# A change to a kernel

A Trainium2 kernel in raw Bass. Each change is traced through the code before it is run; then its result is given, and at the end why.

## The inputs

From the reference program:

~~~python
D_MODEL = 1024
BATCH = 1
SEQ = 256
DEPTH = 2
HEAD_DIM = 64
A_HEADS = 6
A_PAIRS = ((128, 1), (512, 4), (2048, 16))
B_HEADS = 4
B_QK_DIM = 32
B_V_DIM = 2 * B_QK_DIM
C_HEADS = 6
C_Q_LORA = 256
C_KV_LORA = 128
C_NOPE = 64
C_ROPE = 32
C_V = 64
ROPE_THETA = 10000.0
MIX_WIDTH = (A_HEADS + B_HEADS + C_HEADS) * HEAD_DIM
A_COLS = 3 * A_HEADS * HEAD_DIM
B_COLS = B_HEADS * (2 * 2 * B_QK_DIM + B_V_DIM)
C_COLS = C_Q_LORA + C_KV_LORA + C_ROPE
IN_COLS = A_COLS + B_COLS + C_COLS
NUM_BUCKETS = 32
MAX_DISTANCE = 2048
BIAS_HEADS = A_HEADS + B_HEADS
FF_DIM = -(-8 * D_MODEL // (3 * 256)) * 256
Q_BLOCK = 128
DEEPNORM_ALPHA = (2 * DEPTH) ** 0.25
DEEPNORM_BETA = (8 * DEPTH) ** -0.25
LN_EPS = 1e-5
LATENT_EPS = 1e-6
SUBLN_EPS = 1e-5
DEPTH_2 = 1
ROPE_DIM = HEAD_DIM // 4
ROPE_THETA_2 = 500000.0
EPS = 1e-6
NEG_INF = -1e30
FORCED_SCORE = 1e6
NSA_HEADS = 8
NSA_KV_HEADS = 2
NSA_GROUP = NSA_HEADS // NSA_KV_HEADS
CMP_LEN = 32
CMP_STRIDE = 16
CMP_HIDDEN = 128
def setup_inputs(seed=0):
    out = dict(first_inputs(seed))
    for name, value in second_inputs(seed + 1).items():
        if name != "x":
            out[name + "_2"] = value
    return out
def setup_inputs(seed=0):
    import zlib
    import numpy as np
    out = dict(_drawn_inputs(seed))
    spreads = {}
    factors = {'q_norm_g': 8.0,
     'kv_norm_g': 6.632,
     'diff_lambda': 3.542,
     'subln_g': 3.78,
     'b_ada_2': 2.835,
     'g_post_mix_2': 3.644,
     'g_pre_ffn_2': 2.976,
     'g_post_ffn_2': 4.039,
     'cmp_pe_2': 3.973,
     'cmp_b1_2': 64.0,
     'cmp_b2_2': 39.838,
     'g_kv_norm_2': 4.821}
    for name, (base, spread) in spreads.items():
        noise = np.random.default_rng([zlib.crc32(name.encode()), seed]).standard_normal(out[name].shape)
        drawn = base * np.exp(spread * noise) if base else spread * noise
        out[name] = __import__('jax').numpy.asarray(drawn.astype(out[name].dtype))
    for name, factor in factors.items():
        out[name] = (out[name] * factor).astype(out[name].dtype)
    return out
~~~

## The kernel

This version passes the check below. Parts that the changes do not touch are left out, as marked.

~~~python
import math
from contextlib import ExitStack
import numpy as np
import concourse.bass as bass
from concourse import mybir
F32 = mybir.dt.float32
F32R = mybir.dt.float32r
ALU = mybir.AluOpType
ACT = mybir.ActivationFunctionType
AX = mybir.AxisListType
P, S, TT, D = 128, 256, 2, 1024
KC = D // P
# ... lines 13 to 16 left out
HD = 64
# ... lines 18 to 20 left out
CQ = NOPE + ROPE
# ... lines 22 to 24 left out
B_Q, B_K, B_V = 1152, 1408, 1664
# ... lines 26 to 34 left out
SLOTW = 2048
NRAW, NW = 3, 3
# ... lines 37 to 56 left out
NCONST = _const_layout()
def constants():
    c = np.zeros((P, NCONST), np.float32)
    def put(name, value):
        a, b = CC[name]
        c[:, a:b] = np.asarray(value, np.float32).reshape(P, b - a)
# ... lines 63 to 95 left out
FVAT = {}
# ... lines 97 to 111 left out
        self.v, self.col, self.group, self.last = v, col, group, last
# ... lines 113 to 135 left out
SUMS_AT = {0: {0: 0, 1: 1, 2: 0}, 1: {0: 0, 1: 1, 2: 0}, 2: {0: 0, 1: 1, 2: 0, 3: 2}}
# ... lines 137 to 232 left out
def last_mixer_order():
# ... lines 234 to 319 left out
    add(("out", 2, 0), ("out", 2, 1), ("wo", 0, 1), ("wo", 1, 1), ("ht", 1, 0), ("ht", 1, 1), ("wh", "wo", 0), ("wl", "wo", 0))
    return out
ORDER = {0: mixer_order(0), 1: mixer_order(1), 2: last_mixer_order()}
def turns(L, n):
    return "act" if L == 2 and n < 16 else alt(n)
def alt(n):
    return "act" if n % 2 == 0 else "dve"
def plan():
    fills, empties = [], []
    def put(key, bank, eng, later=False):
        fills.append((key, bank, eng))
        if not later:
            empties.append(key)
    def turned(name, L, t, eng, later=False):
        for u in range(2):
            put((name, L, t, u), 4 + 2 * t + u, eng, later)
    def product_turned(key, L, name, to, eng):
        banks = YBANK[L] if key == "y" else (0, 1, 2, 3)
        for h in range(2):
            put((key, L, 0, h), banks[h], "dve")
        put((key, L, 1, 0), banks[2], "dve", later=True)
        if name:
            turned(name, to, 0, eng)
        put((key, L, 1, 1), banks[3], "dve", later=True)
        empties.extend((key, L, 1, h) for h in range(2))
        if name == "hT":
            turned(name, to, 1, eng)
    def ffn(L):
        product_turned("y", L, "hT", L, "act" if L == 2 else "dve")
        for i in range(NGU):
            put(("gu", L, i), 4 + i % 4, "dve")
            if L < 2 and i - 2 in ADA_GU:
                empties.append(("ada", ADA_Q[L][ADA_GU[i - 2]]))
            if L < 2 and i in ADA_GU:
                put(("ada", ADA_Q[L][ADA_GU[i]]), 0, "dve", later=True)
        if L < 2:
            put(("ada", ADA_Q[L][4]), 6, "dve")
            put(("ada", ADA_Q[L][5]), 7, "dve")
        product_turned("d", L, "xT" if L < 2 else None, L + 1, "act" if L == 1 else "dve")
    def mixer(L):
        side = [0]
        def aside(key, eng, later=False):
            put(key, 4 + side[0] % 4, eng, later)
# ... lines 363 to 370 stand in the diff
                for v in range(2):
                    for h in range(2):
                        aside(("G", v, h), "act")
# ... lines 374 to 377 left out
            elif stage == "nT":
                put(("nT", a[0]), a[0] - 2, "act")
# ... lines 380 to 385 left out
            elif stage == "cmpS":
                put(("sc",), 4, "dve")
            elif stage == "cmpT":
                put(("cpt",), 5, "act")
            elif stage == "cmpV":
                for t in range(TT):
                    put(("o", L, 3, t), OBANK[L][3] + t, "dve", later=True)
# ... lines 393 to 406 left out
            elif stage == "ukv":
                for t in range(TT):
                    for h in range(2):
                        aside(("ukv", L, t, h), alt(t))
            elif stage == "ab" and a[0] < 3:
                aside(("ab", L, a[0]), alt(a[0]))
            elif stage == "ab":
                put(("ab", L, a[0]), 2 * (a[0] - 3), alt(a[0]))
            elif stage == "ct":
                aside(("ct", L, a[0]), alt(a[0]))
            elif stage == "flip":
                aside(("flip", a[0]), alt(a[0]))
            elif stage == "S":
                put(("s", L, a[0]), 4, "dve")
            elif stage == "T":
                put(("pt", L, a[0]), 5, turns(L, a[0]))
            elif stage == "V" and JOBS[L][a[0]].last:
                g = JOBS[L][a[0]].group
                for t in range(TT):
                    put(("o", L, g, t), OBANK[L][g] + t, "dve", later=True)
            elif stage == "out" and a[1] < TT:
# ... lines 428 to 435 stand in the diff
    return fills, empties
class Units:
    def __init__(self):
        self.full, self.mine, self.bank, self.eng, self.prev = {}, {}, {}, {}, {}
        counts, last = {"act": 0, "dve": 0}, {}
        fills, empties = plan()
        for n, (key, bank, eng) in enumerate(fills):
# ... lines 443 to 446 left out
        for key in empties:
            counts[self.eng[key]] += 1
            self.mine[key] = counts[self.eng[key]]
U = Units()
def stream():
    out = []
    for L in range(3):
# ... lines 454 to 490 left out
class Steps:
# ... lines 492 to 494 left out
    def go(self, ins, sem=None):
        sem = sem or self.own
        self.n[sem.name] = self.n.get(sem.name, 0) + 1
        ins.then_inc(sem, 1)
        self.last = (sem, self.n[sem.name])
        return self.last
    def settle(self):
        self.eng.wait_ge(*self.last)
    def empty(self, ins, key):
        self.emptied_n += 1
        assert U.mine[key] == self.emptied_n and U.eng[key] == self.name, key
        self.go(ins, self.done)
def program(nc, A, out):
    with ExitStack() as ctx:
# ... lines 509 to 512 left out
        ps = ctx.enter_context(nc.psum_tensor("ps", [P, 8, 512], F32))
        bias_dram = nc.dram_tensor("bias_rows", [A_H + B_H, 384], F32, kind="Internal").ap()
        raw = sb("raw", [P, NRAW, SLOTW])
        wh = sb("wh", [P, NW, SLOTW], F32R)
        wl = sb("wl", [P, NW, SLOTW], F32R)
        x = sb("x", [P, TT, D])
        z = sb("z", [P, TT, D])
        xh = sb("xh", [P, KC, S], F32R)
        xl = sb("xl", [P, KC, S], F32R)
        bias = sb("bias", [P, A_H + B_H, S])
        lnb = sb("lnb", [P, 2, D])
        scratch = sb("scratch", [P, 2, D])
# ... lines 525 to 558 left out
        cst = sb("cst", [P, NCONST])
# ... lines 560 to 576 left out
        va = sb("va", [P, TT, 4])
        rs = sb("rs", [P, TT, 4])
# ... lines 579 to 609 left out
        full, done_act, done_dve, used = sem("full"), sem("done_act"), sem("done_dve"), sem("used")
        done = {"act": done_act, "dve": done_dve}
        landed = [sem(f"landed{i}") for i in range(NRAW)]
        wh_ready, wl_ready, cols_ready, silu_ready, gated_ready = (
            sem(n) for n in ("wh_ready", "wl_ready", "cols_ready", "silu_ready", "gated_ready"))
        s_cst, s_const, s_vec, s_bias_out, s_bias_in, s_out = (sem(n) for n in ("s_cst", "s_const", "s_vec", "s_bias_out", "s_bias_in", "s_out"))
        s_x = [sem(f"s_x{t}") for t in range(TT)]
# ... lines 617 to 623 left out
        act_step, dve_step, pool_step = sem("act_step"), sem("dve_step"), sem("pool_step")
        events = {}
        def ev(*name):
            if name not in events:
                events[name] = sem("ev_" + "_".join(map(str, name)))
            return events[name]
        def wait_full(eng, key):
            eng.wait_ge(full, U.full[key])
        def wait_done(eng, key):
            eng.wait_ge(done[U.eng[key]], U.mine[key])
# ... lines 634 to 668 left out
        def turned(n):
            s = {0: 0, 1: 2, 2: 4, 3: 6, 4: 12, 7: 8, 8: 10}[n]
            return ut[:, s:s + 2, :], ps[:, U.bank[("nT", n)], :].rearrange("p (c n) -> p c n", c=2)
# ... lines 672 to 681 left out
        block = ctx.enter_context(nc.Block())
        @block.sync
        def _(sp):
            def cols(w, a, n, k=KC):
# ... lines 686 to 694 stand in the diff
                kind, L = item[0], item[1] if len(item) > 1 else 2
                if kind == "win":
                    w = A["w_in"][L] if L < 2 else A["w_in_2"][0]
                    m, h = win_width(L, item[2]), item[3]
                    sp.dma_start(slot(n, 0, 4, m), cols(w[512 * h:512 * h + 512, :], BLOCKS[L][item[2]][0], m)).then_inc(got, 16)
                elif kind in ("wo", "dn"):
                    w = {"wo": (A["w_o"], A["w_out_2"]), "dn": (A["w_down"], A["w_down_2"])}[kind]
                    w = w[0][L] if L < 2 else w[1][0]
                    sp.dma_start(slot(n, 0, 2, D), w[S * item[2]:S * item[2] + S, :].rearrange("(k p) n -> p k n", p=P)).then_inc(got, 16)
                elif kind == "gu":
                    for v in range(2):
                        if L < 2:
                            src = cols(A[("w_gate", "w_up")[v]][L], P * item[2], P)
                        else:
                            src = cols(A["w_gate_up_2"][0], FF * v + P * item[2], P)
                        sp.dma_start(slot(n, 1024 * v, KC, P), src).then_inc(got, 16)
                if item == ("win", 2, 2, 0):
                    wait_full(sp, ("d", 1, 1, 1))
                    for v in range(2):
                        for h in range(2):
                            sp.dma_start(w1[v][:, h, :].rearrange("p (c n) -> p c n", c=8),
                                         A["cmp_w1_2"][0, v][1024 * h:1024 * h + 1024, :].rearrange("(c p) n -> p c n", p=P)).then_inc(s_w1[v], 16)
                    sp.dma_start(w_uk.rearrange("p (h e) -> p h e", h=8), A["w_uk_2"][0].rearrange("h r e -> r h e")).then_inc(s_small, 16)
                    sp.dma_start(w_uv.rearrange("p (h e) -> p h e", h=8), A["w_uv_2"][0].rearrange("h r e -> r h e")).then_inc(s_small, 16)
                    sp.dma_start(w_c2.rearrange("p (v e) -> p v e", v=2), A["cmp_w2_2"][0].rearrange("v r e -> r v e")).then_inc(s_small, 16)
                at_item = item[2] if kind == "gu" else NGU + item[2] if kind == "dn" else None
                if L < 2 and at_item in ADA_LOAD:
                    m = ADA_LOAD[at_item]
                    j = 12 * L + m
                    if m < NADA:
                        wait_full(sp, ("o", L, 2, 1))
                    if j >= NADA:
                        sp.wait_ge(ada_summed, j - NADA + 1)
                    h, w = m % 2, A["w_ada_2"][0]
# ... lines 729 to 737 stand in the diff
            use = [0]
            def fill(ins, key):
                filled[0] += 1
                assert U.full[key] == filled[0], key
                ins.then_inc(full, 1)
            def claim(key):
                if U.prev[key] is not None:
                    wait_done(pe, U.prev[key])
                return U.bank[key]
            def parts(item):
                m = SPLIT[item]
                pe.wait_ge(wl_ready, m + 1)
                return wh[:, m % NW, :], wl[:, m % NW, :]
            def columns_ready(name, L, t, u):
                if U.eng[name, L, t, u] == "dve":
                    wait_done(pe, (name, L, t, u))
                else:
                    pe.wait_ge(cols_ready, COLS[name, L] + 2 * t + u + 1)
# ... lines 756 to 759 left out
            mm = nc.tensor.matmul
            def to_columns(name, L, src, t):
                for u in range(2):
                    key = (name, L, t, u)
                    b = claim(key)
# ... lines 765 to 772 stand in the diff
                o = ps[:, U.bank["win", L, i, t], 0:n]
                xs = slice(t * P, (t + 1) * P)
                if i == 0:
                    columns_ready("xT", L, t, h)
                for k in range(4):
                    mm(o, xh[:, 4 * h + k, xs], a[:, k, :], start=h == k == 0, stop=False)
                    mm(o, xh[:, 4 * h + k, xs], b[:, k, :], start=False, stop=False)
                    ins = mm(o, xl[:, 4 * h + k, xs], a[:, k, :], start=False, stop=h == 1 and k == 3)
# ... lines 781 to 784 left out
            def product_rows(kind, unit, L, sh, sl, nk, ready, after=None, between=None):
                ni = nk // 2
                def part(i, t):
                    a, b = (w.rearrange("p (k n) -> p k n", k=2) for w in parts((kind, L, i)))
                    xs = slice(t * P, (t + 1) * P)
# ... lines 790 to 794 left out
                    for k, x3, w3, h in steps:
                        ins = mm(ps[:, 2 * t + h, :], x3[:, k, xs], w3[:, k % 2, h * 512:(h + 1) * 512],
                                 start=k == 0 and w3 is a and x3 is sh, stop=k == nk - 1 and x3 is sl)
                        if k == nk - 1 and x3 is sl:
                            fill(ins, (unit, L, t, h))
# ... lines 800 to 802 left out
                for t in range(TT):
                    for h in range(2):
                        claim((unit, L, t, h))
# ... lines 806 to 816 left out
            def ada(q):
                b = claim(("ada", q))
                pe.wait_ge(ada_summed, 2 * q + 2)
                for c in range(4):
                    ins = mm(ps[:, b, c:c + 1], adasum[:, q % NSUM, c * P:(c + 1) * P], ones[:, 0:1], start=True, stop=True)
# ... lines 822 to 841 left out
            def next_columns(L, t):
                if L:
                    pe.wait_ge(ev("norm2" if L < 2 else "norm_in", L - 1), t + 1)
                else:
                    pe.wait_ge(s_x[t], 16)
                to_columns("xT", L, z if L == 2 else x, t)
            def mid_columns(L, t):
                pe.wait_ge(ev("norm1", L), t + 1)
# ... lines 850 to 912 left out
            def turn_heads(L, n):
# ... lines 914 to 916 left out
                b = claim(("ab", L, n))
                for c in range(2):
                    s = 2 * n + c
                    col = s * P if s < 6 else B_Q + (s - 6) * P
                    for t in range(TT):
                        o = c * S + t * P
                        ins = nc.tensor.transpose(ps[:, b, o:o + P], proj[:, t, col:col + P], ident)
                fill(ins, ("ab", L, n))
            def turn_latents(L):
                pe.wait_ge(ev("latent", L), 1)
                for n, cs in enumerate(((0, 1), (2,))):
                    b = claim(("c", L, n))
# ... lines 929 to 933 left out
            def latent_queries(L):
                pe.wait_ge(s_lora, 32 * (L + 1))
                wait_done(pe, ("c", L, 0))
                for t in range(TT):
                    for h in range(2):
                        key = ("uq", L, t, h)
                        b = claim(key)
                        for k in range(2):
                            ins = mm(ps[:, b, 0:288], cT[:, k, t * P:(t + 1) * P], lora[:, 576 * k + 288 * h:576 * k + 288 * h + 288], start=k == 0, stop=k == 1)
                        fill(ins, key)
            def latent_keys(L):
                wait_done(pe, ("c", L, 1))
                for t in range(TT):
                    for h in range(2):
                        key = ("ukv", L, t, h)
                        b = claim(key)
                        fill(mm(ps[:, b, 0:384], cT[:, 2, t * P:(t + 1) * P], lora[:, 1152 + 384 * h:1536 + 384 * h], start=True, stop=True), key)
            def turn_latent_heads(L, n):
                pe.wait_ge(ev("latent_q", L), 1)
                pe.wait_ge(ev("latent_k", L), 1)
                b = claim(("ct", L, n))
                for c in range(2):
                    s = 2 * n + c
                    col = s * CQ if s < 6 else 960 + (s - 6) * CQ
                    for t in range(TT):
                        o = c * S + t * P
                        ins = nc.tensor.transpose(ps[0:CQ, b, o:o + P], cbuf[:, t, col:col + CQ], ident)
# ... lines 961 to 966 stand in the diff
                pe.wait_ge(ev("mod"), 1)
                for v in range(2):
                    for h in range(2):
                        b = claim(("G", v, h))
                        for c in range(4):
                            k = 4 * h + c
                            ins = mm(ps[:, b, c * P:(c + 1) * P], aff[:, 2 + v, k:k + 1].broadcast_to([P, P]), ident, start=True, stop=True)
# ... lines 974 to 977 left out
            def turn(n):
                src, col, step = rows_at[n]
# ... lines 980 to 982 left out
                b = claim(("nT", n))
                for c in range(2):
                    for t in range(TT):
                        o = c * S + t * P
                        ins = nc.tensor.transpose(ps[:, b, o:o + P], src[:, t, col + c * step:col + c * step + P], ident)
                fill(ins, ("nT", n))
            def turn_index(n):
                pe.wait_ge(ev("index_rows"), 1)
                b = claim(("idxT", n))
# ... lines 992 to 997 left out
            def index_logits(h):
                wait_done(pe, ("idxT", 2))
                b = claim(("lg", h))
                q = 64 * (h % 2)
                for t in range(TT):
                    ins = mm(ps[:, b, 0:P] if t == 0 else ps[:, b, P:384], ut[q:q + 64, 8 + h // 2, t * P:(t + 1) * P], ut[q:q + 64, 14, 0:(t + 1) * P], start=True, stop=True)
                fill(ins, ("lg", h))
            def turn_compressed():
                pe.wait_ge(ev("ckv_rows"), 1)
                b = claim(("ckvT",))
# ... lines 1008 to 1053 left out
            def turn_compressed_probs():
                pe.wait_ge(ev("cmp_probs"), 1)
                b = claim(("cpt",))
# ... lines 1057 to 1059 left out
            def compressed_values():
                wait_done(pe, ("cpt",))
                pe.wait_ge(ev("vblk"), 1)
                for t in range(TT):
                    b = claim(("o", 2, 3, t))
                    fill(mm(ps[:, b, :], cpT[:, t * P:(t + 1) * P], vblk.rearrange("p h d -> p (h d)"), start=True, stop=True), ("o", 2, 3, t))
            def turn_outputs(L, g, t):
# ... lines 1067 to 1073 left out
                b = claim(("ht", L, g, t))
# ... lines 1075 to 1077 left out
            def heads_part(L, ks, t):
                i = ks[0] // 2
                a, b = (w.rearrange("p (k n) -> p k n", k=2) for w in parts(("wo", L, i)))
                xs = slice(t * P, (t + 1) * P)
                steps = [(k, x3, w3, h) for k in ks for x3, w3 in ((xh, a), (xh, b), (xl, a)) for h in range(2)]
# ... lines 1083 to 1088 left out
                if ks[0] == 0:
                    for h in range(2):
                        claim(("y", L, t, h))
                for k, x3, w3, h in steps:
                    ins = mm(ps[:, U.bank["y", L, t, h], :], x3[:, k, xs], w3[:, k % 2, h * 512:(h + 1) * 512],
                             start=k == 0 and w3 is a and x3 is xh, stop=k == KC - 1 and x3 is xl)
                    if k == KC - 1 and x3 is xl:
                        fill(ins, ("y", L, t, h))
                        if (t, h) == (1, 0):
                            mid_columns(L, 0)
                return ins
            def mixer(L):
# ... lines 1101 to 1107 stand in the diff
                    elif stage == "idxT":
                        turn_index(*a)
                    elif stage == "lg":
                        index_logits(*a)
# ... lines 1112 to 1160 left out
                for i in (1, 2):
                    leave(heads_part(L, (2 * i, 2 * i + 1), 1), ("wo", L, i))
                heads_part(L, (6, 7), 1)
                mid_columns(L, 1)
# ... lines 1165 to 1171 stand in the diff
            if name == "xT":
                return aff[:, 0, c:c + 1], modv[:, c:c + 1]
            return aff[:, 1, c:c + 1], modv[:, 24 + c:25 + c]
        def feed(split, item, kind):
            m = SPLIT[item] + NW
            if m < len(SPLITS) and SPLITS[m][0] in kind:
                split(SPLITS[m])
        def start(split, kind, L, a=0, b=NW):
            m = SPLIT[(kind, L, 0, 0) if kind == "win" else (kind, L, 0)]
            for k in SPLITS[m + a:m + b]:
                split(k)
        @block.scalar
        def _(act):
            me = Steps(act, act_step, done_act, "act")
            activation = nc.scalar.activation
            def copy(dst, src, key):
                wait_full(act, key)
                me.empty(activation(dst, src, ACT.Copy), key)
            def split(item):
# ... lines 1191 to 1195 left out
                me.go(activation(wh[:, m % NW, 0:n], raw[:, ITEM[item] % NRAW, 0:n], ACT.Copy), wh_ready)
            def columns(name, L, t):
                if name == "xT" and L == 2:
                    act.wait_ge(ev("mod"), 1)
                for u in range(2):
                    key = (name, L, t, u)
                    wait_full(act, key)
                    b = U.bank[key]
                    if U.eng[key] == "dve":
                        me.go(activation(xh[:, 4 * u:4 * u + 4, t * P:(t + 1) * P], ps[:, b, :].rearrange("p (c n) -> p c n", c=4), ACT.Copy), ev("upper"))
                        continue
                    for c in range(4):
                        g, s = affine(name, 4 * u + c)
                        ins = activation(vcols[:, 2 * t + u, c * P:(c + 1) * P], ps[:, b, c * P:(c + 1) * P], ACT.Identity, bias=s, scale=g)
                    me.empty(ins, key)
            def exponents(L, k):
                j = JOBS[L][k]
                wait_done(act, ("s", L, k))
                for t in range(TT):
                    a, e = score_cols(j, t)
                    ins = activation(probs[:, k % 4, a:e], probs[:, k % 4, a:e], ACT.Exp, bias=nmx[:, k % 4, t:t + 1],
                                     accum_out=sums[:, SUMS_AT[L][j.group], t, j.col:j.col + 1])
# ... lines 1218 to 1247 left out
            def gain_rows():
                act.wait_ge(ev("resid", 1, 2), 2)
# ... lines 1250 to 1262 left out
            def mixer(L):
                for stage, *a in ORDER[L]:
# ... lines 1265 to 1276 left out
                    elif stage == "ckvT":
                        key, g = ("ckvT",), FVAT["g_kv_norm_2"]
                        wait_full(act, key)
                        me.empty(activation(cT[:, 0, :], ps[:, U.bank[key], 0:S], ACT.Copy, scale=fv[:, g:g + 1]), key)
# ... lines 1281 to 1283 left out
                    elif stage == "nT" and a[0] == 6:
                        wait_full(act, ("nT", 6))
                        me.empty(shifted(activation, 6, ACT.Copy), ("nT", 6))
                    elif stage == "nT" and U.eng["nT", a[0]] == "act":
# ... lines 1288 to 1290 left out
                        copy(*turned(a[0]), ("nT", a[0]))
# ... lines 1292 to 1311 left out
                    elif stage == "ab" and alt(a[0]) == "act":
                        key = ("ab", L, a[0])
                        copy(ut[:, 2 * a[0]:2 * a[0] + 2, :], ps[:, U.bank[key], :].rearrange("p (c n) -> p c n", c=2), key)
                    elif stage == "ct" and alt(a[0]) == "act":
                        key = ("ct", L, a[0])
                        copy(ut[0:CQ, 10 + 2 * a[0]:12 + 2 * a[0], :], ps[0:CQ, U.bank[key], :].rearrange("p (c n) -> p c n", c=2), key)
                    elif stage == "flip" and alt(a[0]) == "act":
# ... lines 1319 to 1321 left out
                        exponents(L, *a)
                    elif stage == "T":
                        turned_probs(L, *a)
# ... lines 1325 to 1337 stand in the diff
                    key = ("gu", L, i)
                    wait_full(act, key)
                    me.go(activation(gsilu[:, i % 4, :], ps[:, U.bank[key], 0:S], ACT.Silu), silu_ready)
                for i in range(FC // 2 - NW):
                    feed(split, ("dn", L, i), "dn")
            def to_gates(L):
                for t in range(TT):
                    if L == 2:
                        squares(L, "y", t)
                    if t == 0:
                        start(split, "gu", L, 0, 1)
# ... lines 1349 to 1369 stand in the diff
                gates(L)
                to_win(L + 1)
            L = 2
# ... lines 1373 to 1375 left out
            for t in range(TT):
                squares(L, "d", t)
        @block.vector
        def _(dve):
            me = Steps(dve, dve_step, done_dve, "dve")
            V = nc.vector
            def copy(dst, src, key):
                wait_full(dve, key)
                me.empty(V.tensor_copy(dst, src), key)
            def split(item):
                m = SPLIT[item]
                dve.wait_ge(wh_ready, m + 1)
                n = split_width(item)
                me.go(V.tensor_tensor(wl[:, m % NW, 0:n], raw[:, ITEM[item] % NRAW, 0:n], wh[:, m % NW, 0:n].bitcast(F32), ALU.subtract), wl_ready)
            uppers = [0]
            def columns(name, L, t):
                for u in range(2):
                    key = (name, L, t, u)
                    a, b = (w[:, 4 * u:4 * u + 4, t * P:(t + 1) * P] for w in (xh, xl))
                    if U.eng[key] == "dve":
                        uppers[0] += 1
                        dve.wait_ge(ev("upper"), uppers[0])
                        src = ps[:, U.bank[key], :].rearrange("p (c n) -> p c n", c=4)
                        me.empty(V.tensor_tensor(b, src, a.bitcast(F32), ALU.subtract), key)
                        continue
                    wait_done(dve, key)
                    v = vcols[:, 2 * t + u, :].rearrange("p (c n) -> p c n", c=4)
                    me.go(V.tensor_copy(a, v))
                    me.settle()
                    me.go(V.tensor_tensor(b, v, a.bitcast(F32), ALU.subtract), cols_ready)
            def norm_stats(L, unit, ln, t):
                for h in range(2):
                    key = (unit, L, t, h)
                    wait_full(dve, key)
                    xs = x[:, t, 512 * h:512 * h + 512]
                    me.empty(V.scalar_tensor_tensor(out=xs, in0=xs, scalar=ALPHA, in1=ps[:, U.bank[key], :], op0=ALU.mult, op1=ALU.add), key)
                    me.settle()
                    me.go(V.bn_stats(st[:, t, h, :], xs))
# ... lines 1414 to 1416 left out
                me.go(V.tensor_scalar(va[:, t, 0:1], mv[:, t, 1:2], 1e-5, None, ALU.add), ev("var", ln, L))
# ... lines 1418 to 1444 left out
            def ffn(L):
                for i in range(NGU):
                    feed(split, ("gu", L, i), ("gu", "dn"))
# ... lines 1448 to 1450 left out
                    me.empty(V.tensor_tensor(g, gsilu[:, i % 4, :], ps[:, U.bank[key], S:2 * S], ALU.mult), key)
# ... lines 1452 to 1463 left out
                for i in range(FC // 2 - NW):
                    feed(split, ("dn", L, i), "dn")
# ... lines 1466 to 1472 left out
            def to_gates(L):
                for t in range(TT):
                    if L < 2:
# ... lines 1476 to 1494 stand in the diff
                        if t == 1:
                            start(split, "win", L, 2)
                        norm_rows(L - 1, 2, t)
# ... lines 1498 to 1513 stand in the diff
                r = rec[:, gp, :, 0:n]
                for t in range(TT):
                    wait_full(dve, ("o", L, g, t))
# ... lines 1517 to 1525 left out
                for t in range(TT):
# ... lines 1527 to 1529 left out
                    dst = {"A": (z, 0), "B": (tw, 0), "C": (z, Z_LAT), "slc": (z, 0), "win": (tw, 0), "cmp": (tw, 0), "dsa": (z, 512)}[kind]
                    d = dst[0][:, t, dst[1]:dst[1] + n * HD]
                    me.empty(V.tensor_tensor(d.rearrange("p (h d) -> p h d", d=HD), o, rr, ALU.mult), key)
# ... lines 1533 to 1576 left out
            def masked(L, k):
                j, key = JOBS[L][k], ("s", L, k)
                wait_full(dve, key)
                for t in range(TT):
                    a, e = score_cols(j, t)
                    me.go(V.tensor_tensor_reduce(out=probs[:, k % 4, a:e], in0=ps[:, U.bank[key], a:e], in1=mask_of(j, t), scale=j.scale,
                                                 scalar=-3.4e38, op0=ALU.add, op1=ALU.max, accum_out=mx[:, k % 4, t:t + 1]))
                me.settle()
                me.empty(V.tensor_scalar(nmx[:, k % 4, :], mx[:, k % 4, :], -1.0, None, ALU.mult), key)
# ... lines 1586 to 1603 stand in the diff
                w = [tmp[:, i * TT * n * half:(i + 1) * TT * n * half].rearrange("p (t h d) -> p t h d", t=TT, h=n) for i in range(4)]
                for i, (u, v) in enumerate(((a, cb), (b, sb_), (b, cb), (a, sb_))):
                    me.go(V.tensor_tensor(w[i], u, v, ALU.mult))
                me.settle()
                me.go(V.tensor_tensor(a, w[0], w[1], ALU.subtract))
                return V.tensor_tensor(b, w[2], w[3], ALU.add)
# ... lines 1610 to 1616 stand in the diff
                me.settle()
                me.go(V.tensor_reduce(lamp[:, :, :].rearrange("p a b -> p (a b)"), junk[:, 0:128].rearrange("p (i d) -> p i d", d=32), AX.X, ALU.add), ev("lamsum"))
                for n, cnt in enumerate((N_A, N_B)):
                    wait_full(dve, ("fv", n))
                    me.empty(V.tensor_copy(fv[:, n * N_A:n * N_A + cnt], ps[:, U.bank["fv", n], 0:cnt]), ("fv", n))
# ... lines 1622 to 1626 left out
                me.empty(V.tensor_scalar(brow[:, :], ps[0:A_H + B_H, U.bank["relb",], 0:384], cv("biasscale")[0:A_H + B_H, :], None, ALU.mult), ("relb",))
# ... lines 1628 to 1642 left out
            def latent_sums(L):
                wait_done(dve, ("win", L, 0, 0))
                wait_done(dve, ("win", L, 0, 1))
                for t in range(TT):
                    for i, (a, n) in enumerate(((C_IN, QL), (C_IN + QL, KVL))):
                        v = proj[:, t, a:a + n]
                        me.go(V.tensor_tensor_reduce(out=junk[:, 512 * t + a - C_IN:512 * t + a - C_IN + n], in0=v, in1=v, scale=1.0, scalar=0.0, op0=ALU.mult, op1=ALU.add, accum_out=va[:, t, i:i + 1]))
                me.settle()
                me.go(V.tensor_scalar(va[:, :, 0:1], va[:, :, 0:1], 1.0 / QL, 1e-6, ALU.mult, ALU.add))
                me.go(V.tensor_scalar(va[:, :, 1:2], va[:, :, 1:2], 1.0 / KVL, 1e-6, ALU.mult, ALU.add), ev("var_lat", L))
            def latents(L):
                dve.wait_ge(ev("rstd_lat", L), 1)
                for t in range(TT):
                    for i, (a, n) in enumerate(((0, QL), (QL, KVL))):
                        ins = V.tensor_scalar(z[:, t, Z_LAT + a:Z_LAT + a + n], proj[:, t, C_IN + a:C_IN + a + n], rs[:, t, i:i + 1], None, ALU.mult)
# ... lines 1658 to 1678 left out
            def rope2(col, n, semaphore=None):
                xs = proj[:, :, col:col + n * HD] if n > 1 else proj[:, :, col:col + R2]
                xs = xs.rearrange("p t (h d) -> p t h d", h=n)[:, :, :, 0:R2]
                me.go(rope(xs, c2, s2, junk, n, R2 // 2), semaphore)
# ... lines 1683 to 1800 left out
            def mixer(L):
                pieces = {g: outputs(L, g) for g in range(len(GROUPS[L]))}
                for stage, *a in ORDER[L]:
# ... lines 1804 to 1870 left out
                    elif stage == "ab" and alt(a[0]) == "dve":
                        key = ("ab", L, a[0])
                        copy(ut[:, 2 * a[0]:2 * a[0] + 2, :], ps[:, U.bank[key], :].rearrange("p (c n) -> p c n", c=2), key)
                    elif stage == "ct" and alt(a[0]) == "dve":
                        key = ("ct", L, a[0])
                        copy(ut[0:CQ, 10 + 2 * a[0]:12 + 2 * a[0], :], ps[0:CQ, U.bank[key], :].rearrange("p (c n) -> p c n", c=2), key)
                    elif stage == "flip":
                        key = ("flip", a[0])
                        if alt(a[0]) == "dve":
# ... lines 1880 to 1887 left out
                    elif stage == "out":
                        next(pieces[a[0]], None)
                    elif stage == "subnorm":
# ... lines 1891 to 1897 stand in the diff
                ffn(L)
                if L == 1:
                    a = FVAT["b_ada_2"]
# ... lines 1901 to 1906 left out
                to_win(L + 1)
            L = 2
            mixer(L)
# ... lines 1910 to 1916 stand in the diff
            gp.dma_start(hot[:, :], A["hot"]).then_inc(s_const, 16)
            gp.dma_start(relb[0:32, :], A["rel_bias"]).then_inc(s_const, 16)
            gp.dma_start(relb[32:34, :], A["which"]).then_inc(s_const, 16)
            for rows, names, base in ((rowsA, ROWS_A, 0), (rowsB, ROWS_B, N_A)):
                for n, k in names:
                    at = FVAT[n] - base
                    gp.dma_start(rows[at:at + k, :], A["rows_" + n]).then_inc(s_vec, 16)
            for i in range(2):
                gp.dma_start(rowsA[B2K:B2K + 1, 64 * i:64 * i + 64], A["cmp_b2_2"][0, 0:1, :]).then_inc(s_vec, 16)
            for l in range(DEPTH):
                gp.dma_start(lamin[:, l, :], A["diff_lambda"][l].rearrange("a b -> (a b)").partition_broadcast(P)).then_inc(s_vec, 16)
                gp.dma_start(sg[:, l, :], A["subln_g"][l].partition_broadcast(P)).then_inc(s_vec, 16)
            gp.dma_start(b2v[:, :], A["cmp_b2_2"][0, 1].partition_broadcast(P)).then_inc(s_vec, 16)
# ... lines 1930 to 1934 left out
            def load_affine(name, l):
                for i, s in enumerate("gb"):
                    gp.dma_start(lnb[:, i, :], A[name + "_" + s][l].partition_broadcast(P)).then_inc(s_lnb, 16)
            def power(dst, src, wait, value, signal):
                gp.wait_ge(wait, value)
                n = src.shape[-1]
                h = half[:, 0:n] if len(src.shape) == 2 else half[:, 0:2 * n].rearrange("p (a b) -> p a b", a=2)
                gp.tensor_tensor(dst, src, h, ALU.pow).then_inc(signal, 1)
            def load_lora(L):
                gp.dma_start(lora[:, 0:1152].rearrange("p (k n) -> p k n", k=2), A["w_uq"][L].rearrange("(k p) n -> p k n", p=P)).then_inc(s_lora, 16)
                gp.dma_start(lora[:, 1152:1920], A["w_ukv"][L]).then_inc(s_lora, 16)
# ... lines 1946 to 1950 left out
            for L in range(DEPTH):
                power(rs[:, :, 0:2], va[:, :, 0:2], ev("var_lat", L), 1, ev("rstd_lat", L))
                wait_full(gp, ("ukv", L, 1, 1))
                load_affine("ln1", L)
                power(rb[:, :, :], vb[:, :, :], ev("var_b", L), 1, ev("rstd_b", L))
                for ln in (1, 2):
# ... lines 1957 to 1963 stand in the diff
                            load_affine("ln2", L)
                        else:
                            load_lora(1)
            wait_full(gp, ("d", 1, 1, 1))
            for v in range(2):
                col, n = FVAT["cmp_pe_2"] + 16 * v, 17 + 3 * v
                me.go(gp.tensor_tensor(ut[:, n, 0:32:2], fv[:, col:col + 16], ones[:, 0:16], ALU.mult), ev("pe_columns") if v else None)
            power(rs[:, :, 0:1], va[:, :, 0:1], ev("var_ckv"), 1, ev("rstd_ckv"))
            for t in range(TT):
                power(rs[:, t, 0:1], va[:, t, 0:1], ev("var_y"), t + 1, ev("rstd_y"))
                power(rs[:, t, 1:2], va[:, t, 1:2], ev("var_mid"), t + 1, ev("rstd_mid"))
            for t in range(TT):
                power(rs[:, t, 0:1], va[:, t, 0:1], ev("var_d"), t + 1, ev("rstd_d"))
# ... lines 1977 to 1980 left out
def kernel(**inputs):
# ... lines 1982 to 1987 left out
    arrays["consts"], arrays["hot"], arrays["which"] = constants()
    A = {}
    for name, a in arrays.items():
        A[name] = nc.dram_tensor("in_" + name, a.shape, mybir.dt.from_np(a.dtype), kind="ExternalInput").ap()
    for name, k in ROWS_A + ROWS_B:
        ap = A[name]
        A["rows_" + name] = bass.AP(ap.tensor, 0, [[P, k], [1, P]])
    out = nc.dram_tensor("out", (1, S, D), F32, kind="ExternalOutput").ap()
    program(nc, A, out)
    r = run_bass_kernel_spmd(nc, [{"in_" + n: a for n, a in arrays.items()}], core_ids=[0])
    return r.results[0]["out"]
~~~

## The check

Each version is built for the chip and then run in the instruction-level simulator with its race detector on. The run must end, and the outputs must be finite and agree with the reference within bounds. A version can fail by a data race, a semaphore race, a deadlock, NaN or inf, wrong values, a read of memory that it has not written, or a refusal by the build. The simulator fills memory that was never written with NaN and refuses most reads of bytes that still belong to an earlier tile. The race detector takes semaphore waits and drains, with what follows from them, as order. Queue order serves between TensorE's matmuls and transposes, except in the row-tile case below; on another engine it does not order a compute instruction's write after an earlier compute instruction's read, whatever the distance. It also counts as data races, when nothing orders them, two engines on one PSUM bank and 32-partition quadrant, reads included; two matmuls from different row tiles of one tiling mode into one bank and quadrant; and two Pool instructions in which different Q7 cores both read or both write the same 16 partitions, the cores being counted from each operand's start partition. A wait on an engine's compute instruction covers its earlier compute instructions. Most reads of SBUF or PSUM bytes last written under another tensor's name are refused, padding included.

## Change 1, to the kernel above

~~~diff
--- before.py
+++ after.py
@@ -363,8 +363,8 @@
             side[0] += 1
         for stage, *a in ORDER[L]:
             if stage == "win" and a[1] == 1:
-                put(("win", L, a[0], a[2]), 2 * a[2] + a[0] % 2, alt(a[2]), later=L and a[0] == a[2] == 0)
-            elif stage == "second" and L:
+                put(("win", L, a[0], a[2]), 2 * a[2] + a[0] % 2, alt(a[2]), later=a[0] == a[2] == 0)
+            elif stage == "second":
                 turned("xT", L, 1, "act" if L == 2 else "dve")
                 empties.append(("win", L, 0, 0))
             elif stage == "gains":
@@ -428,8 +428,7 @@
                 empties.append(("o", L, a[0], a[1]))
             elif stage == "ht":
                 put(("ht", L, a[0], a[1]), ({0: 0, 1: 4} if L == 2 else {0: 0, 1: 2, 2: 4})[a[0]] + a[1], "dve")
-    for t in range(TT):
-        turned("xT", 0, t, "dve")
+    turned("xT", 0, 0, "dve")
     for L in range(3):
         mixer(L)
         ffn(L)
@@ -686,9 +685,10 @@
                 return w[:, a:a + n].rearrange("(k p) n -> p k n", p=P)
             def slot(n, a, k, w):
                 return raw[:, n % NRAW, a:a + k * w].rearrange("p (k n) -> p k n", k=k)
-            for t in range(TT):
-                sp.dma_start(x[:, t, :], A["x"][0, t * P:(t + 1) * P, :]).then_inc(s_x[t], 16)
+            sp.dma_start(x[:, 0, :], A["x"][0, 0:P, :]).then_inc(s_x[0], 16)
             for n, item in enumerate(ITEMS):
+                if n == 2:
+                    sp.dma_start(x[:, 1, :], A["x"][0, P:S, :]).then_inc(s_x[1], 16)
                 if n >= NRAW:
                     sp.wait_ge(wl_ready, SPLIT[ITEMS[n - NRAW]] + 1)
                 got = landed[n % NRAW]
@@ -729,9 +729,11 @@
                     sp.dma_start(adaw[:, j % NADA, :].rearrange("p (k n) -> p k n", k=4),
                                  cols(w[512 * h:512 * h + 512, :], 512 * ADA_Q[L][m // 2], 512)).then_inc(ada_landed[j % NADA], 16)
             for t in range(TT):
-                sp.wait_ge(ev("out_rows", t), 1)
-                sp.dma_start(out[0, t * P:(t + 1) * P, :], x[:, t, :]).then_inc(s_out, 16)
-            sp.wait_ge(s_out, 32)
+                for h in range(2):
+                    wait_done(sp, ("d", 2, t, h))
+                    n = slice(512 * h, 512 * h + 512)
+                    sp.dma_start(out[0, t * P:(t + 1) * P, n], x[:, t, n]).then_inc(s_out, 16)
+            sp.wait_ge(s_out, 64)
         @block.tensor
         def _(pe):
             filled = [0]
@@ -765,8 +767,23 @@
                     for c in range(4):
                         ins = nc.tensor.transpose(ps[:, b, c * P:(c + 1) * P], src[:, t, (4 * u + c) * P:(4 * u + c + 1) * P], ident)
                     fill(ins, key)
+            def first_part(n):
+                claim(("win", 0, 0, 0))
+                o = ps[:, U.bank["win", 0, 0, 0], 0:n]
+                a, b = (w[:, 0, 0:4 * n].rearrange("p (k n) -> p k n", k=4) for w in (wh, wl))
+                columns_ready("xT", 0, 0, 0)
+                pe.wait_ge(wh_ready, 1)
+                for xs in (xh, xl):
+                    for k in range(4):
+                        mm(o, xs[:, k, 0:P], a[:, k, :], start=k == 0 and xs is xh, stop=False)
+                pe.wait_ge(wl_ready, 1)
+                for k in range(4):
+                    mm(o, xh[:, k, 0:P], b[:, k, :], start=False, stop=False)
             def win_part(L, i, h, t):
                 n = win_width(L, i)
+                if (L, i, h, t) == (0, 0, 0, 0):
+                    first_part(n)
+                    return
                 a, b = (w[:, 0:4 * n].rearrange("p (k n) -> p k n", k=4) for w in parts(("win", L, i, h)))
                 if h == 0:
                     claim(("win", L, i, t))
@@ -961,6 +978,7 @@
                 fill(ins, ("ct", L, n))
             def flip_bias(n):
                 pe.wait_ge(s_bias_in, 16)
+                pe.wait_ge(s_cst, 32)
                 b = claim(("flip", n))
                 fill(mm(ps[:, b, :], cv("flip"), bias[:, 2 * n:2 * n + 2, :].rearrange("p h n -> p (h n)"), start=True, stop=True), ("flip", n))
             def gain_rows():
@@ -1101,7 +1119,7 @@
                 for stage, *a in ORDER[L]:
                     if stage == "win":
                         win_part(L, *a)
-                    elif stage == "second" and L:
+                    elif stage == "second":
                         next_columns(L, 1)
                     elif stage == "gains":
                         gain_rows()
@@ -1165,7 +1183,6 @@
                 ffn(L)
             pe.wait_ge(s_cst, 16)
             next_columns(0, 0)
-            next_columns(0, 1)
             for L in range(3):
                 mixer(L)
         def affine(name, c):
@@ -1325,13 +1342,18 @@
                     elif stage == "ht":
                         heads_columns(L, *a)
             def squares(L, unit, t):
-                wait_full(act, (unit, L, t, 1))
-                b = U.bank[unit, L, t, 0]
-                zs = z[:, t, :].rearrange("p (a b) -> p a b", a=2)
-                me.go(activation(zs, ps[:, b:b + 2, :], ACT.Square, accum_out=va[:, t, 0:1]), ev("squares", unit))
-            def square_rows(unit, col, wait, value, t):
-                act.wait_ge(wait, value)
-                me.go(activation(z[:, t, :], x[:, t, :], ACT.Square, accum_out=va[:, t, col:col + 1]), ev("squares", unit))
+                for h in range(2):
+                    wait_full(act, (unit, L, t, h))
+                    n = slice(512 * h, 512 * h + 512)
+                    me.go(activation(scratch[:, t, n], ps[:, U.bank[unit, L, t, h], :], ACT.Square, accum_out=va[:, t, 2 * h:2 * h + 1]), ev("squares", unit))
+            def square_rows(unit, t):
+                for h in range(2):
+                    if unit == "mid":
+                        wait_done(act, ("y", 2, t, h))
+                    else:
+                        act.wait_ge(ev("resid", 1, 2), t + 1)
+                    n = slice(512 * h, 512 * h + 512)
+                    me.go(activation(scratch[:, t, n], x[:, t, n], ACT.Square, accum_out=va[:, t, 2 * h + 1:2 * h + 2]), ev("squares", unit))
             def gates(L):
                 for i in range(NGU):
                     feed(split, ("gu", L, i), ("gu", "dn"))
@@ -1349,21 +1371,25 @@
                     else:
                         start(split, "gu", L, 1, 2)
                     if L == 2:
-                        square_rows("mid", 1, ev("mixed"), t + 1, t)
+                        square_rows("mid", t)
                     columns("hT", L, t)
                 start(split, "gu", L, 2)
             def to_win(L):
                 start(split, "win", L, 0, 1)
                 for t in range(TT):
                     if L == 2:
-                        square_rows("in", 0, ev("resid", 1, 2), t + 1, t)
+                        square_rows("in", t)
                     if t == 0:
                         start(split, "win", L, 1, 2)
                     columns("xT", L, t)
                     if t == 0:
                         start(split, "win", L, 2)
-            act.dma_start(cst[:, :], A["consts"]).then_inc(s_cst, 16)
-            to_win(0)
+            act.dma_start(cst[:, 0:P], A["consts"][:, 0:P]).then_inc(s_cst, 16)
+            columns("xT", 0, 0)
+            start(split, "win", 0, 0, 1)
+            act.dma_start(cst[:, P:NCONST], A["consts"][:, P:NCONST]).then_inc(s_cst, 16)
+            start(split, "win", 0, 1)
+            columns("xT", 0, 1)
             for L in range(DEPTH):
                 mixer(L)
                 to_gates(L)
@@ -1476,19 +1502,17 @@
                         norm_stats(L, "y", 1, t)
                         norm_rows(L, 1, t)
                     else:
-                        add_gated(L, "y", 0, t, ev("mixed"))
+                        add_gated(L, "y", 0, t)
                         if t == 0:
                             start(split, "gu", L, 0, 1)
-                        mean_rms(t, "mid", 1, ev("squares", "mid"), t + 1, ev("var_mid"))
+                        mean_rms(t, "mid", 1)
                         dve.wait_ge(ev("rstd_mid"), t + 1)
-                        me.go(V.tensor_scalar(z[:, t, :], x[:, t, :], rs[:, t, 1:2], None, ALU.mult), ev("norm1", L))
+                        me.go(V.tensor_scalar(z[:, t, :], x[:, t, :], rs[:, t, 1:2], D ** 0.5, ALU.mult, ALU.mult), ev("norm1", L))
                     if L < 2 and t == 0:
                         start(split, "gu", L, 0, 1)
                     columns("hT", L, t)
                 start(split, "gu", L, 1)
             def to_win(L):
-                if L == 0:
-                    start(split, "win", L, 0, 1)
                 for t in range(TT):
                     if L:
                         norm_stats(L - 1, "d", 2, t)
@@ -1498,16 +1522,14 @@
                     if L == 2:
                         if t == 0:
                             start(split, "win", L, 0, 1)
-                        mean_rms(t, "in", 0, ev("squares", "in"), t + 1, ev("var_in"))
+                        mean_rms(t, "in", 1)
                         dve.wait_ge(ev("rstd_in"), t + 1)
-                        me.go(V.tensor_scalar(z[:, t, :], x[:, t, :], rs[:, t, 0:1], None, ALU.mult), ev("norm_in", 1))
+                        me.go(V.tensor_scalar(z[:, t, :], x[:, t, :], rs[:, t, 1:2], D ** 0.5, ALU.mult, ALU.mult), ev("norm_in", 1))
                     elif L and t == 0:
                         start(split, "win", L, 0, 1)
                     columns("xT", L, t)
                     if t == 0:
                         start(split, "win", L, 1, 2)
-                if L == 0:
-                    start(split, "win", L, 2)
             def outputs(L, g):
                 gp, n = SUMS_AT[L][g], {0: (6, 8, 6), 1: (6, 8, 6), 2: (8, 8, 8, 8)}[L][g]
                 kind = GROUPS[L][g]
@@ -1586,18 +1608,20 @@
             def turned_probs(L, n):
                 if turns(L, n) == "dve":
                     copy(*pt_views(L, n), ("pt", L, n))
-            def mean_rms(t, unit, col, sem_in, want, out_sem):
-                dve.wait_ge(sem_in, want)
-                me.go(V.tensor_scalar(va[:, t, col:col + 1], va[:, t, col:col + 1], 1.0 / D, 1e-6, ALU.mult, ALU.add), out_sem)
-            def add_gated(L, unit, v, t, signal):
-                mean_rms(t, unit, 0, ev("squares", unit), t + 1, ev("var_" + unit))
+            def mean_rms(t, unit, col):
+                dve.wait_ge(ev("squares", unit), 2 * t + 2)
+                me.go(V.tensor_scalar(va[:, t, col:col + 1], va[:, t, col:col + 1], va[:, t, col + 2:col + 3], D * 1e-6, ALU.add, ALU.add), ev("var_" + unit))
+            def add_gated(L, unit, v, t):
+                for h in range(2):
+                    key, n = (unit, L, t, h), slice(512 * h, 512 * h + 512)
+                    dve.wait_ge(ev("squares", unit), 2 * t + h + 1)
+                    me.go(V.scalar_tensor_tensor(out=z[:, t, n], in0=ps[:, U.bank[key], :], scalar=D ** 0.5, in1=lnb[:, v, n], op0=ALU.mult, op1=ALU.mult))
+                mean_rms(t, unit, 0)
                 dve.wait_ge(ev("rstd_" + unit), t + 1)
+                me.settle()
                 for h in range(2):
-                    key = (unit, L, t, h)
-                    me.empty(V.scalar_tensor_tensor(out=z[:, t, 512 * h:512 * h + 512], in0=ps[:, U.bank[key], :], scalar=rs[:, t, 0:1],
-                                                    in1=lnb[:, v, 512 * h:512 * h + 512], op0=ALU.mult, op1=ALU.mult), key)
-                me.settle()
-                me.go(V.tensor_tensor(x[:, t, :], x[:, t, :], z[:, t, :], ALU.add), signal)
+                    key, n = (unit, L, t, h), slice(512 * h, 512 * h + 512)
+                    me.empty(V.scalar_tensor_tensor(out=x[:, t, n], in0=z[:, t, n], scalar=rs[:, t, 0:1], in1=x[:, t, n], op0=ALU.mult, op1=ALU.add), key)
             def rope(xs, c, s, tmp, n, half, dst=None):
                 a, b = xs[:, :, :, 0:half], xs[:, :, :, half:2 * half]
                 cb, sb_ = (v.unsqueeze(2).broadcast_to([P, TT, n, half]) for v in (c, s))
@@ -1610,7 +1634,7 @@
             c1, s1, c2, s2 = (cv(n).rearrange("p (t d) -> p t d", t=TT) for n in ("cos1", "sin1", "cos2", "sin2"))
             def vectors():
                 dve.wait_ge(s_vec, 16 * 22)
-                dve.wait_ge(s_cst, 16)
+                dve.wait_ge(s_cst, 32)
                 for l in range(DEPTH):
                     v = lamin[:, l, :].rearrange("p (i j d) -> p i j d", i=2, j=2)
                     me.go(V.tensor_tensor(junk[:, 64 * l:64 * l + 64].rearrange("p (i d) -> p i d", i=2), v[:, :, 0, :], v[:, :, 1, :], ALU.mult))
@@ -1891,7 +1915,9 @@
                         subnorm(L)
                     elif stage == "ht":
                         heads_columns(L, *a)
-            to_win(0)
+            columns("xT", 0, 0)
+            start(split, "win", 0)
+            columns("xT", 0, 1)
             for L in range(DEPTH):
                 mixer(L)
                 to_gates(L)
@@ -1910,7 +1936,7 @@
             to_gates(L)
             ffn(L)
             for t in range(TT):
-                add_gated(L, "d", 1, t, ev("out_rows", t))
+                add_gated(L, "d", 1, t)
         @block.gpsimd
         def _(gp):
             me = Steps(gp, pool_step)
@@ -1957,7 +1983,7 @@
                     for t in range(TT):
                         power(rs[:, t, 0:1], va[:, t, 0:1], ev("var", ln, L), t + 1, ev("rstd", ln, L))
                         if (L, ln) == (1, 2):
-                            power(rs[:, t, 0:1], va[:, t, 0:1], ev("var_in"), t + 1, ev("rstd_in"))
+                            power(rs[:, t, 1:2], va[:, t, 1:2], ev("var_in"), t + 1, ev("rstd_in"))
                     if (L, ln) != (1, 2):
                         gp.wait_ge(ev("norm%d" % ln, L), 2)
                         if ln == 1:
~~~

### Trace

1. The hunks, in order.
- Plan: `win` (L=0, block 0, t=0) is now emptied late. `second` now also turns xT for L=0, t=1, in banks 6 and 7.
- The preamble of the plan turns only xT t=0, in banks 4 and 5.
- SP: the `x` row tile 1 DMA moves to n == 2.
- SP: output goes in four halves after `wait_done(("d",2,t,h))`; `s_out` reaches 64.
- PE: `first_part` (bank 0) reorders the first win products.
- PE: `flip_bias` waits `s_cst` 32; `second` runs for L=0; the early `next_columns(0, 1)` goes.
- ACT: `squares` and `square_rows` work by halves into `scratch`, with sums in `va` columns 0/2 and 1/3.
- ACT: `to_win` calls change; `cst` loads in two DMAs; the start order changes.
- DVE: `add_gated`, `mean_rms`, the norm scaling by `D ** 0.5`, the start order, and `s_cst` 32.
- Pool: the destination of the `var_in` power becomes `rs[:, t, 1:2]`.

2. Can PE's `s_cst >= 16` be met by parts of both constant DMAs? ACT issues the second only after `columns("xT", 0, 0)`, which does `wait_full(act, key)`. That fill comes from PE after `pe.wait_ge(s_cst, 16)`. So the first DMA contributed all 16 before the second was issued. The Trainium skill's DMA page warns of two in-flight DMAs sharing a semaphore; here they are never in flight together. DVE's `vectors` and PE's `flip_bias` wait for 32. Where `ident` lies in `cst` is left out, so columns 0 to 127 holding it cannot be read here.

3. Startup cycle? SP issues x tile 0, items 0 and 1, x tile 1, then item 2, all before the first `n >= NRAW` wait at n = 3. ACT: columns t=0, split 0 (`wh_ready` 1), splits 1 and 2, then columns t=1. DVE: columns t=0, splits 0 to 2, columns t=1. DVE's split m waits `wh_ready >= m+1`, which ACT supplies before it blocks on xT t=1. PE does win h=0 and h=1 for t=0 with `wl_ready` 1 and 2 before `second`. No cycle is visible. ORDER[0] itself is left out, so the place of its `second` against other DVE empties is not visible.

4. `first_part` arithmetic: it issues xh·a with start at k=0, then xl·a, then xh·b, twelve products into bank 0. `start=h == k == 0` is false for h=1, so `win_part` adds to them. `columns_ready` goes through DVE's done count, after the `upper` wait, and covers xh and xl. `wh_ready` 1 covers a, and `wl_ready` 1 covers b. The sum is the same set of terms. The h=0 call had no fill due, the end of the group being at `h == 1 and k == 3`.

5. Halved squares. For t=0 the increments are 1 (h=0) and 2 (h=1); for t=1 they are 3 and 4. `add_gated` waits `2 * t + h + 1`, so DVE reads a bank only after ACT has finished that bank, and ACT's next bank differs. `mean_rms` waits 2, then 4. Counts agree.

6. `add_gated` reads back z on the same engine. Is that ordered? `me.settle()` waits on `me.last`, the `mean_rms` instruction, which follows both z writes; a wait covers earlier ones. The PSUM read precedes the empty of the same key too. Values: z = y·32·gain, and x += z·rs, with rs = (sum + D·1e-6)^-0.5. Since 32·(sum + D·eps)^-0.5 = (mean + eps)^-0.5, this is right, provided `rs` comes from the combined sum.

7. Which column does each Pool power read? `y`: `mean_rms(t, unit, 0)` writes `va[:, t, 0:1]`, and the power reads column 0. `mid`: `mean_rms(t, "mid", 1)` writes column 1, and the power reads `va[:, t, 1:2]` into `rs[:, t, 1:2]`. `d`: column 0 and column 0. `in`: `mean_rms(t, "in", 1)` writes `va[:, t, 1:2]` from columns 1 and 3, but the line is `power(rs[:, t, 1:2], va[:, t, 0:1], ev("var_in"), t + 1, ev("rstd_in"))`. It reads column 0.

8. What lies in column 0 then? `square_rows("in", t)` writes `2 * h + 1`, that is columns 1 and 3, so nothing there refreshes column 0. The last printed writer is `norm_stats(1, "d", 2, t)`: `V.tensor_scalar(va[:, t, 0:1], mv[:, t, 1:2], 1e-5, None, ALU.add)`, the variance of the residual before LayerNorm. It is finite and written, so no NaN or unwritten read arises. The Pool read is ordered too: DVE's variance write precedes its `var_in` increment, and DVE goes on only after `rstd_in`.

9. Effect: `z = x * rs[:, t, 1:2] * D ** 0.5` now equals x·32·(var + 1e-5)^-0.5. The intended factor is 32·(sum of squares + 1024e-6)^-0.5, where a sum over 1024 elements of order one is about 1024. With a variance of order one the factor is about 32 instead of about 1. Both row tiles take it, t=0 and t=1. `norm_in` rows feed `to_columns("xT", 2, z, t)` and every projection of the last layer. Query-key scores would grow by roughly the square, so the softmax changes; later RMS norms cannot undo that. Exponents take the row maximum off through `bias=nmx`, which speaks against overflow.

10. Remaining places. Output: SP waits on DVE's done for the exact half whose x write carries that increment; four DMAs give 64. `square_rows("mid")` waits done of each y half before reading x. ACT's writes to `scratch` between y, mid and d follow DVE waits on `squares`. `rs[:, t, 1:2]` was last read, in the printed lines, by DVE's `latents(1)`, before the `var_in` increment. Column 3 of `va` is within width 4. Any other name over the `scratch` bytes, and the users in `norm_rows`, are left out. The new second scalars (column pointer plus immediate, or two multiplies) are ordinary Vector operands.

11. Weighing. Startup, semaphore counts and halves close on printed lines; the hidden `scratch` users and ORDER[0] stay open but show no fault. The `var_in` power reading column 0 while its operand sits in column 1 is certain on every schedule, is properly ordered and yields finite numbers. The forecast is that the run ends and its outputs disagree with the reference by far more than rounding.

Verdict before the run: it gives wrong values (chance of passing: 4 in 100).

### Result

The version passed the check. It also gave the right result on a Trainium2 chip.

## Why change 1 passed

A near version failed with a data race:

~~~text
PsumBankConflict: PSUM bank conflict (core 0): Activation READ(ps) and the earlier DVE READ(ps) both use PSUM bank 0, partitions 0-31, and nothing orders them: the earlier instruction is DVE instruction #1122 and engine Activation is only synchronized with DVE instructions through #1121.
[cut]
~~~

From that version to this one:

~~~diff
--- before.py
+++ after.py
@@ -1615,5 +1615,5 @@
                 for h in range(2):
                     key, n = (unit, L, t, h), slice(512 * h, 512 * h + 512)
-                    wait_full(dve, key)
+                    dve.wait_ge(ev("squares", unit), 2 * t + h + 1)
                     me.go(V.scalar_tensor_tensor(out=z[:, t, n], in0=ps[:, U.bank[key], :], scalar=D ** 0.5, in1=lnb[:, v, n], op0=ALU.mult, op1=ALU.mult))
                 mean_rms(t, unit, 0)
~~~

In `add_gated`, DVE now reads `ps[:, U.bank[key], :]` before `mean_rms`, so the wait inside `mean_rms` no longer covers that read. ACT's `squares` reads the same bank for the same `(unit, L, t, h)`. The line that orders them is `dve.wait_ge(ev("squares", unit), 2 * t + h + 1)`. ACT makes one increment per half, so the targets are 1, 2, 3 and 4, and each is reached only when ACT has finished that half's bank.

The near version had `wait_full(dve, key)` there. That orders DVE after PE's fill but not against ACT, which waits for the same fill. The message reports this hazard: an Activation read and a DVE read on PSUM bank 0, partitions 0-31, unordered. The gated reads in `add_gated` and `squares` are the likely pair; the message does not give the source lines.

The passing kernel before the change was protected because `add_gated` called `mean_rms` first, with a wait for `t + 1` whole-row squares.

The deciding rule is in the check's text and the message, and the Trainium skill's PSUM page agrees: two engines reading one bank and quadrant collide on trn2, raise an error and mostly return wrong data. The near version on a chip: not run.

The `in` norm also holds: its half sums in columns 1 and 3 are combined into column 1 of `va`, and its power operand and its result both use column 1.

The trace in hindsight. Step 7 went wrong. It quoted `va[:, t, 0:1]` as the source of the `var_in` power after the change. The added line is `power(rs[:, t, 1:2], va[:, t, 1:2], ev("var_in"), t + 1, ev("rstd_in"))`; column 0 stands only in the removed line. Step 1 had already named only the destination as changed. Comparing both operands with the added line would have shown that `mean_rms(t, "in", 1)`, the power and the `norm_in` scaling agree.

Step 8's stale variance, step 9's factor of about 32 and the finding in step 11 all rest on that misreading and fall with it. The passing version has no such fault.

Step 5 did close the real risk with the right counts, but step 11 did not name it as the riskiest access. The counts in steps 4 and 10, twelve products and 64 for `s_out`, stand.

To carry over. When a PSUM read on one engine is moved ahead of a helper that held the wait, check that it still waits for the other engine's read of the same bank, per half, since a wait for the matmul's fill does not order two readers. Before a finding rests on one operand's column, copy that operand afresh from the added line of the diff.
